# A change to a kernel

A Trainium2 kernel in raw Bass. Each change is traced through the code before it is run; then its result is given, and at the end why.

## The inputs

From the reference program:

~~~python
D_MODEL = 2048
BATCH = 1
SEQ = 256
DEPTH = 1
DEC_BATCH = 8
DEC_SEQ = 4
PAST_LEN = 2048
PAGE_SIZE = 128
N_HEADS = 8
HEAD_DIM = 128
ATTN_WIDTH = N_HEADS * HEAD_DIM
IDX_HEADS = 16
IDX_DIM = 64
TOPK_MAX = 256
CONV_WIDTH = D_MODEL // 2
CONV_K = 3
D_FF = 4 * D_MODEL
N_BUCKETS = 32
MAX_DISTANCE = 128
Q_BLOCK = 64
EPS = 1e-6
SPLITS = (ATTN_WIDTH, ATTN_WIDTH, ATTN_WIDTH,
          IDX_HEADS * IDX_DIM, IDX_DIM, IDX_HEADS,
          CONV_WIDTH, CONV_WIDTH, CONV_WIDTH,
          D_MODEL, D_MODEL)
N_IN = sum(SPLITS)
kernel_name = "hybrid_dsa_shortconv_gated_step"
_drawn_inputs = setup_inputs
def setup_inputs(seed: int = 0) -> dict:
    key = jax.random.key(seed)
    ks = jax.random.split(key, 20)
    n_pages = PAST_LEN // PAGE_SIZE
    n_pool = (DEC_BATCH * n_pages * 5) // 4
    nrm = lambda k, shape, scale: jax.random.normal(k, shape, jnp.float32) * scale
    page_table = jax.random.permutation(ks[0], n_pool)[:DEC_BATCH * n_pages].reshape(DEC_BATCH, n_pages).astype(jnp.int32)
    return {
        "x_prompt": nrm(ks[1], (BATCH, SEQ, D_MODEL), 1.0),
        "x_sample": nrm(ks[2], (DEC_BATCH, DEC_SEQ, D_MODEL), 1.0),
        "cache_k": nrm(ks[3], (DEPTH, n_pool, PAGE_SIZE, N_HEADS, HEAD_DIM), 1.0),
        "cache_v": nrm(ks[4], (DEPTH, n_pool, PAGE_SIZE, N_HEADS, HEAD_DIM), 1.0),
        "cache_kidx": nrm(ks[5], (DEPTH, n_pool, PAGE_SIZE, IDX_DIM), 1.0),
        "state_conv": nrm(ks[6], (DEPTH, DEC_BATCH, CONV_K - 1, CONV_WIDTH), 1.0),
        "page_table": page_table,
        "rel_bias": nrm(ks[7], (N_BUCKETS, N_HEADS), 0.1),
        "norm_mix_g": 1.0 + nrm(ks[8], (DEPTH, D_MODEL), 0.01),
        "w_in": nrm(ks[9], (DEPTH, D_MODEL, N_IN), D_MODEL ** -0.5),
        "conv_w": nrm(ks[10], (DEPTH, CONV_K, CONV_WIDTH), CONV_K ** -0.5),
        "w_pa": nrm(ks[11], (DEPTH, ATTN_WIDTH, D_MODEL), ATTN_WIDTH ** -0.5),
        "w_pb": nrm(ks[12], (DEPTH, CONV_WIDTH, D_MODEL), CONV_WIDTH ** -0.5),
        "w_o": nrm(ks[13], (DEPTH, D_MODEL, D_MODEL), D_MODEL ** -0.5),
        "norm_mlp_g": 1.0 + nrm(ks[14], (DEPTH, D_MODEL), 0.01),
        "w_mlp_in": nrm(ks[15], (DEPTH, D_MODEL, D_FF), D_MODEL ** -0.5),
        "w_mlp_out": nrm(ks[16], (DEPTH, D_FF, D_MODEL), D_FF ** -0.5),
        "norm_final_g": 1.0 + nrm(ks[17], (D_MODEL,), 0.01),
    }
def setup_inputs(seed=0):
    import zlib
    import numpy as np
    out = dict(_drawn_inputs(seed))
    spreads = {}
    factors = {'rel_bias': 42.596,
     'norm_mix_g': 3.937,
     'norm_mlp_g': 37.381,
     'norm_final_g': 31.854,
     'cache_k': 4.249,
     'cache_v': 4.803,
     'cache_kidx': 4.708}
    for name, (base, spread) in spreads.items():
        noise = np.random.default_rng([zlib.crc32(name.encode()), seed]).standard_normal(out[name].shape)
        drawn = base * np.exp(spread * noise) if base else spread * noise
        out[name] = __import__('jax').numpy.asarray(drawn.astype(out[name].dtype))
    for name, factor in factors.items():
        out[name] = (out[name] * factor).astype(out[name].dtype)
    return out
~~~

## The kernel

This version passes the check below. Parts that the changes do not touch are left out, as marked.

~~~python
from contextlib import ExitStack
import concourse.bass as bass
from concourse import mybir
ALU = mybir.AluOpType
ACT = mybir.ActivationFunctionType
F32 = mybir.dt.float32
I32 = mybir.dt.int32
F32R = mybir.dt.float32r
U32 = mybir.dt.uint32
AX_X = mybir.AxisListType.X
P = 128
D = 2048
KT = D // P
SEQ = 256
DB, DT = 8, 4
NS = DB * DT
TOK = SEQ + NS
H, HD = 8, 128
AW = H * HD
IH, ID = 16, 64
CW = 1024
CT = CW // P
DFF = 4 * D
# ... lines 24 to 26 left out
TOPK = 256
# ... lines 28 to 34 left out
EPS = 1e-6
# ... lines 36 to 38 left out
CN = 256
# ... lines 40 to 48 left out
KW = ID + IH
SEGS = [QI0, Q0, K0, V0, CX0, CC0, CB0]
# ... lines 51 to 53 left out
KP, VP = 15, 32
AP0 = VP
NEWKEY = 35
TAPS_AT = (46, 49, 52)
SHARED = range(4, 62)
# ... lines 59 to 66 stand in the diff
def dve_low(u):
    p, j = divmod(u, 8)
    return p < 2 or u == 8 * KP + 4 or KP < p < VP and j in ((1, 4, 6) if p < VP - 1 else (2, 6)) or VP <= p < VP + 8 and j % 2 == 1
def dve_lows(end):
    return sum(dve_low(u) for u in range(end))
def offsets(layout):
    at, out = 0, {}
# ... lines 74 to 77 left out
CP, CPW = offsets(CONST_P)
CE, CEW = offsets(CONST_E)
class Chain:
    def __init__(self, eng, sem):
        self.eng, self.sem, self.n, self.base = eng, sem, 0, None
    def __call__(self, ins):
        ins.then_inc(self.sem, 1)
        self.n += 1
        self.eng.wait_ge(self.sem, self.n if self.base is None else self.base + self.n)
    def enter(self, t, per, first=0):
        self.n -= first * per
        self.base, self.per, self.n0 = t * per, per, self.n
# ... lines 90 to 92 left out
        self.base = None
def build(nc, I, O):
    with ExitStack() as ctx:
        place = {}
        top = [-(-nc.sbuf_base // 64) * 64]
        def sb(name, shape, dt=F32, at=None):
            n = 4
            for d in shape[1:]:
                n *= d
            if at is None:
                at, top[0] = top[0], top[0] + -(-n // 32) * 32
            place[name] = at
            return nc.alloc_sbuf_tensor_at(name, shape, dt, offset=at)
        def view(t, a, shape, parts=P):
            n = 1
            for s in shape:
                n *= s
            v = t[0:parts, a:a + n]
            if len(shape) == 1:
                return v
            names = "abcd"[:len(shape)]
            return v.rearrange(f"p ({' '.join(names)}) -> p {' '.join(names)}", **dict(zip(names, shape)))
        wring = sb("wring", [P, RING, CK, CN])
        xT = sb("xT", [P, KT, TOK])
        hA = sb("hA", [P, KT, TOK])
        zB = sb("zB", [P, KT, TOK])
        G = sb("G", [P, 2 * KT * TOK])
        qT = sb("qT", [P, H, TOK])
        kT = sb("kT", [P, H, TOK])
        uv = sb("uv", [P, CT * (SEQ + 2) + CT * DB * 6])
# ... lines 123 to 128 left out
        cp = sb("cp", [P, CPW])
# ... lines 130 to 136 left out
        small = sb("small", [P, 64])
        rinv = sb("rinv", [P, TOK])
        gcol = sb("gcol", [P, 3 * KT + 3 * CT])
# ... lines 140 to 158 left out
        ones = sb("ones", [P, P])
        eps = sb("eps", [P, 1])
# ... lines 161 to 185 left out
        uH, uL = sb("uH", [P, KT, TOK], F32R, at=place["zB"]), sb("uL", [P, KT, TOK], F32R, at=place["G"] + 4 * KT * TOK)
        qiT, ccT = view(G, 0, [H, TOK]), view(G, 0, [CT, TOK])
        qi = [qiT[:, 2 * p:2 * p + 2, :] for p in range(4)]
        cbT = view(G, 2304, [CT, TOK])
        biasW = view(G, 4608, [H, SEQ])
        Vp = view(G, 6656, [2, AW])
# ... lines 192 to 201 stand in the diff
        Amat = view(scw, 1024, [DB, P], 2 * NS)
        Wc = view(zf, 4096, [DB, 2 * NS])
        wk = view(qf, 0, [KT, KW])
        wkh = sb("wkh", [P, KT, KW], F32R, at=place["knrep"])
        wkl = sb("wkl", [P, KT, KW], F32R, at=place["qT"])
        wiT = scw[0:IH, 0:TOK]
        ssq = small[:, 0:3]
        root3, half3 = small[:, 4:7], small[:, 8:11]
        sqj = (hA[:].rearrange("p a b -> p (a b)")[:, 0:D], hA[:].rearrange("p a b -> p (a b)")[:, D:2 * D])
# ... lines 211 to 216 stand in the diff
        rlp = sb("rlp", [P, 4, 3 * P], at=place["knrep"])
        vT = view(uv, 0, [H, TOK])
        up = view(uv, 0, [CT, SEQ + 2])
        us = view(uv, CT * (SEQ + 2), [CT, DB, 6])
# ... lines 221 to 226 left out
        def const(name, rows=P):
            where, t = (CP, cp) if name in CP else (CE, ce)
            a, n = where[name]
            return t[0:rows, a:a + n]
# ... lines 231 to 237 stand in the diff
            "win_evac chunk_used vl_pool vl_dve ptf_ready ptw_read newpos_read rbk_ready qn_turned qn_copied q_wide rows_ready oneb_ready oneb_turned oneb_copied "
            "bias_done bias_copied wh_piece cc_evac "
            "pscore_done pscore_relu pscore_acc kp_turned kp_copied sscore_done sscore_relu scomb_done scomb_added "
            "nat_done nat_copied vn_out kn_out comb_ready spread_done pads_zero "
# ... lines 242 to 248 stand in the diff
        ks = [ctx.enter_context(nc.semaphore(f"rows_in{i}")) for i in range(RK)]
        pages_in = [ctx.enter_context(nc.semaphore(f"pages_in{i}")) for i in range(DB)]
        xt_in = [ctx.enter_context(nc.semaphore(f"xt_in{i}")) for i in range(len(XT_PIECES))]
        scratch = nc.dram_tensor("bias_scratch", [H, P * (TW + 1)], F32, kind="Internal").ap()
        NPAIR = 4 * len(SEGS) + 16
        UNIT = 8
        C_MIX = UNIT * NPAIR
        C_WO = C_MIX + 16
        C_MLP = C_WO + 16
# ... lines 258 to 262 left out
                eng.wait_ge(S["vl_dve"], d)
        def low_done(eng, u):
            if dve_low(u):
# ... lines 266 to 271 stand in the diff
                eng.wait_ge(S["cc_evac"], min(n - 20, 4))
        block = ctx.enter_context(nc.Block())
        @block.sync
        def _(eng):
            def load(out, name, pair, a, k, sem):
                src = I[name][bass.ds(pair, 1), :, a * CN:(a + k) * CN].rearrange("o p n -> p (o n)")
# ... lines 278 to 283 left out
            def x_part(i):
                a, b = XT_PIECES[i]
                eng.dma_start(xT[:, a:b, :].rearrange("p k n -> p (k n)"), I["x_t"][:, a * TOK:b * TOK]).then_inc(xt_in[i], 16)
            eng.dma_start(gcol[:], I["gains"]).then_inc(S["gains_in"], 16)
# ... lines 288 to 294 left out
            for i in range(4):
                lows_done(eng, 2 * i + 2)
                load(raw[i], "w_in", 1, CK // 2 * i, CK // 2, ld[i])
                if i == 1:
                    eng.dma_start(xs, I["x_sample"]).then_inc(S["xs_in"], 16)
                    eng.dma_start(xin[:, 0, :], I["x_prompt"][0:P, :]).then_inc(S["x_in"], 16)
                elif i == 3:
                    eng.dma_start(wk, I["w_kiwi"].rearrange("p (k n) -> p k n", k=KT)).then_inc(S["wk_in"], 16)
                    eng.dma_start(xin[:, 1, :], I["x_prompt"][P:SEQ, :]).then_inc(S["x1_in"], 16)
            with nc.allow_non_contiguous_dma(reason="128 page numbers, turned"):
                eng.dma_start(ptT[:], I["page_table"].rearrange("b g -> g b")).then_inc(S["ptT_in"], 16)
            eng.dma_start(ce, I["const_e"]).then_inc(S["early_in"], 16)
            win(2)
            eng.dma_start(cp[:, P:], I["const_p"][:, P:]).then_inc(S["consts_in"], 16)
            eng.dma_start(rb[:], I["rel_bias"]).then_inc(S["rb_in"], 16)
            eng.dma_start(rbs[1:NB, :], I["rel_bias"][0:NB - 1, :]).then_inc(S["small_in"], 16)
            eng.dma_start(rbr[:].rearrange("p a b -> p (a b)"),
                          I["rel_bias"][0:DT, :].rearrange("(o a) b -> o (a b)", o=1).to_broadcast([P, DT * H])).then_inc(S["small_in"], 16)
            for t in range(DT):
                eng.dma_start(pti[t:NS:DT, :], I["page_table"]).then_inc(S["small_in"], 16)
# ... lines 315 to 328 left out
            eng.wait_ge(S["chunk_used"], C_MIX)
            eng.dma_start(xT[:].rearrange("p k n -> p (k n)"), I["x_t"]).then_inc(S["x_back"], 16)
            with eng.Fori(1, 4) as t:
                turn2(mix_chunks(t), t * 4 - 1)
# ... lines 333 to 339 stand in the diff
                          t * 4 + (C_MLP - C_MIX + 32 * f - 1))
# ... lines 341 to 353 stand in the diff
                return PM[r0:r0 + rows, i, a:a + n]
            def transpose(out, in_):
                n = in_.shape[0]
                return pe.transpose(out, in_, cp[0:n, 0:n])
            def win_half(p, half, after=None):
                if half == 0 and p >= 2:
                    evac_done(pe, p - 1)
                for j in range(4):
                    low_done(pe, UNIT * p + 4 * half + j)
                    if p == 0:
                        pe.wait_ge(S["gl_ready"], CK * half + 2 * j + (1 if half + j == 0 else 2))
# ... lines 365 to 367 left out
                    for o, n in (((0, 0), (1, 0), (0, 1), (1, 1)) if p + half + j == 0 else ((0, 0), (0, 1), (1, 0), (1, 1))):
                        if p + half + j == 0 and (o, n) == (0, 1):
                            pe.wait_ge(S["gl_ready"], 2)
# ... lines 371 to 383 left out
            def product3(i, split, b0, rhs, k0, first, last, high=None):
                pe.wait_ge(S["wl_ready"], split)
                rh, rl_ = rhs
                for o in range(2):
                    for k in range(CK):
                        wh, wl = (w[:, k, o * P:o * P + P] for w in (WH[:, i % 2] if high is None else high, WL[:, i % 2]))
                        out = bank(b0 + o, 0, TOK)
                        pe.matmul(out, wh, rh[:, k0 + k, :], start=(first and k == 0), stop=False)
                        pe.matmul(out, wh, rl_[:, k0 + k, :], start=False, stop=False)
# ... lines 393 to 399 stand in the diff
                        if first:
                            if i == 0 and relu is not None:
                                pe.wait_ge(S["relu_raw"], relu)
                                pe.wait_ge(before, m0 - 4)
                            else:
                                pe.wait_ge(before, m0 - 1 if i == 0 else m0)
                            if norm is not None and i < 2:
# ... lines 407 to 436 stand in the diff
                for o in range(2):
                    out = bank(2 + o, 0, TOK)
                    for k in range(CK):
                        wh, wl = (w[:, 1, k, o * P:o * P + P] for w in (WH, WL))
# ... lines 441 to 457 stand in the diff
                    m = pe.matmul(bank(4, 0, TOK), ones[:], sacc[:, j, :], start=(j == 0), stop=(j == 1))
                m.then_inc(S["sumsq"], 1)
            tok_tiles = ((0, P), (P, P), (SEQ, NS))
            pe.wait_ge(S["consts_set"], 3)
            for i in range(WARM):
                pe.matmul(bank(7, 0, P), ones[:], ones[:], start=True, stop=True)
            def rwide():
                pe.wait_ge(S["diag_ready"], 1)
                for q, (a, n) in enumerate(tok_tiles):
                    m = pe.matmul(bank(5, a, n), ones[:], dg[:, q, 0:n], start=True, stop=True)
                m.then_inc(S["rwide_done"], 1)
# ... lines 469 to 515 left out
            def scores_at(half):
                def after(j):
                    at = 4 * half + j
# ... lines 519 to 525 left out
            def turn_keys(b):
                pe.wait_ge(pages_in[b], 16)
                for c in range(2):
                    at = 2 * b + c
                    if at >= 2:
                        pe.wait_ge(S["kp_copied"], at - 1)
# ... lines 532 to 674 left out
            def prompt_logits(h):
# ... lines 676 to 678 left out
                pe.matmul(bank(4, P, SEQ), qT[:, h, P:SEQ], kT[:, h, 0:SEQ], start=True, stop=True).then_inc(S["plog_done"], 1)
# ... lines 680 to 686 left out
            def prompt_out(h):
# ... lines 688 to 691 left out
                pe.matmul(bank(7, P, P), Vp[:, 1, h * HD:h * HD + HD], pT[:, SEQ:3 * P], start=False, stop=True).then_inc(S["po_done"], 1)
            def tops(j):
                if j == 3:
                    pe.wait_ge(S["nat_copied"], 8)
                    pe.wait_ge(S["soft_ready"], 1)
                    transpose(bank(4, 0, P, H), small[:, 0:H]).then_inc(S["soft_turned"], 1)
            def sums(j):
# ... lines 699 to 701 left out
                elif j == 3:
                    pe.wait_ge(S["soft_ready"], 3)
                    pe.matmul(bank(5, 0, H), const("b4"), small[:, 16:16 + H], start=True, stop=True).then_inc(S["soft_turned"], 1)
# ... lines 705 to 717 left out
            def values_at(p, half):
                def after(j):
                    v = UNIT * (p - VP) + 4 * half + j
                    if v == 1:
                        pe.wait_ge(S["sp_ready"], 1)
                        pe.wait_ge(S["vn_in"], 16 * DT)
# ... lines 724 to 755 left out
            with pe.Fori(1, 4) as t:
                mix_turn(t, False)
            wide(C_WO, (YH, YL), S["res_add"], 0, S["yl_ready"], 8)
            for f in range(DFF // D):
                wide(C_MLP + 32 * f, (XH, XL), S["yl_ready"], 8 * (f + 1), S["res_add"], 8 * (f + 1),
# ... lines 761 to 766 stand in the diff
                return PM[r0:r0 + rows, i, a:a + n]
            def copy(out, in_, **kw):
                return act.activation(out, in_, ACT.Copy, **kw)
            act.dma_start(cp[:, 0:P], I["const_p"][:, 0:P]).then_inc(S["ident_in"], 16)
            def gain_pair(w):
                act.wait_ge(S["res_add"], w + 1)
# ... lines 773 to 775 left out
            def root(n, b):
                act.wait_ge(S["sumsq"], n)
                act.activation(rinv[:], bank(b, 0, TOK), ACT.Sqrt, bias=eps[:, 0:1], scale=1.0 / D).then_inc(S["rms_ready"], 1)
# ... lines 779 to 788 left out
            def highs(end):
                for u in range(split[0], min(end, C_MIX)):
# ... lines 791 to 796 left out
                    copy(VH[:, u % 4], raw[u // 2 % 4][:, 2 * (u % 2):2 * (u % 2) + 2, :]).then_inc(S["vh_ready"], 1)
# ... lines 798 to 800 left out
            def gain_high(k):
                act.wait_ge(xt_in[sum(a <= k for a, _ in XT_PIECES) - 1], 16)
                copy(uH[:, k, :], xT[:, k, :], scale=gcol[:, k:k + 1]).then_inc(S["gh_ready"], 1)
            def high_x(k):
                act.wait_ge(S["hx_ready"], k + 1)
                copy(hH[:, k, :], bank(6 + k % 2, 0, TOK)).then_inc(S["hh_ready"], 1)
# ... lines 807 to 815 left out
            act.activation(sqj[0][0:NS], xs, ACT.Square, accum_out=ssq[0:NS, 2:3]).then_inc(S["ssq_act"], 1)
            highs(UNIT + 8)
            act.wait_ge(S["wk_in"], 16)
            copy(wkh[:], wk).then_inc(S["wkh_ready"], 1)
            act.wait_ge(S["x1_in"], 16)
            act.wait_ge(S["ssq_act"], 1)
            act.activation(sqj[0], xin[:, 1, :], ACT.Square, accum_out=ssq[:, 1:2]).then_inc(S["ssq_act"], 1)
            act.wait_ge(S["ssq_act"], 2)
            act.wait_ge(S["ssq_dve"], 1)
            act.activation(root3, ssq, ACT.Sqrt, bias=eps[:, 0:1], scale=1.0 / D).then_inc(S["rms_ready"], 1)
            highs(2 * UNIT + 3)
            act.wait_ge(S["rwide_done"], 1)
            copy(rinv[:], bank(5, 0, TOK)).then_inc(S["rinv_copied"], 1)
            highs(2 * UNIT + 4)
            wis = float(ID) ** -0.5 * float(IH) ** -0.5
            for k in range(KT):
# ... lines 832 to 834 left out
                if k == 8:
                    act.wait_ge(S["win_turned"], 1)
                    copy(wiN[:, 0:2, :], bank(4, 0, 2 * IH), scale=wis).then_inc(S["wi_copied"], 1)
                    for r in (0, NS):
                        copy(wiN[r:r + NS, 2, :], bank(4, 2 * IH, IH, NS), scale=wis).then_inc(S["wi_copied"], 1)
            act.wait_ge(S["kiwi_copied"], 3)
            act.dma_start(O["kidx_prompt"], kiT[0:ID, 0:SEQ]).then_inc(S["kept_out"], 16)
            act.dma_start(O["kidx_sample"], kiT[0:ID, SEQ:TOK]).then_inc(S["kept_out"], 16)
            def table_out():
                act.wait_ge(S["tab_done"], 1)
                copy(table, bank(6, 0, TW)).then_inc(S["tab_copied"], 1)
                act.wait_ge(S["tab_copied"], 1)
                act.dma_start(scratch.rearrange("h (r a w) -> (h r) a w", r=P // H, w=TW + 1)[:, :, 0:TW],
                              table.unsqueeze(1).to_broadcast([P, H, TW])).then_inc(S["tab_out"], 16)
            def evac(p, out, func=ACT.Copy):
                highs(UNIT * p + 12)
                act.wait_ge(S["chunk_used"], UNIT * p + UNIT)
                act.activation(out, PM[:, 2 * (p % 2):2 * (p % 2) + 2, 0:TOK], func).then_inc(S["win_evac"], 1)
# ... lines 853 to 862 left out
            copy(Wc.rearrange("p a b -> p (a b)"), bank(0, 0, 2 * DB * NS)).then_inc(S["wc_copied"], 1)
# ... lines 864 to 912 left out
            def rows_copy(n):
# ... lines 914 to 925 left out
                elif n == 7:
                    act.dma_start(O["v_sample"], vn).then_inc(S["vn_out"], 16)
                    act.wait_ge(S["state_in"], 16)
                    copy(us[:, :, :, 0:2], stT).then_inc(S["nat_copied"], 1)
            for p in range(12, 28):
# ... lines 931 to 934 left out
                elif p == KP + 2:
                    highs(UNIT * p + 8)
                    act.wait_ge(S["bias_done"], 1)
                    copy(lgb.rearrange("p u h -> p (u h)"), bank(5)).then_inc(S["bias_copied"], 1)
                    act.dma_start(stT.rearrange("p i b j -> p (i b j)"), I["state_conv"]).then_inc(S["state_in"], 16)
                    act.wait_ge(S["win_evac"], 12)
                    act.dma_start(O["k_prompt"].rearrange("p (h s) -> p h s", h=H), kT[:, :, 0:SEQ]).then_inc(S["kept_out"], 16)
# ... lines 942 to 946 left out
                if p == 26:
                    highs(UNIT * p + 8)
                    act.wait_ge(S["ul_ready"], 1)
                    act.dma_start(O["conv_prompt"], ulp.rearrange("p i j -> p (i j)")).then_inc(S["u_out"], 16)
                    act.dma_start(O["conv_sample"], uls.rearrange("p i b j -> p (i b j)")).then_inc(S["u_out"], 16)
# ... lines 952 to 958 left out
                if p in (KP + 5, KP + 6):
                    name, rows = ("k_sample", knrep) if p == KP + 5 else ("v_sample", vnrep)
# ... lines 961 to 967 left out
            def prompt_turned(h):
# ... lines 969 to 971 left out
                copy(pT[:], bank(5, 0, 3 * P)).then_inc(S["pt_copied"], 1)
            def prompt_copied(h):
                act.wait_ge(S["po_done"], h + 1)
                copy(zB[:, h, 0:SEQ], bank(7, 0, SEQ)).then_inc(S["po_copied"], 1)
            def prompt_exp(h):
                act.wait_ge(S["pmax_ready"], h + 1)
                for i, (a, b) in enumerate(((0, P), (P, 3 * P))):
                    act.activation(lps[h % 2][:, a:b], lps[h % 2][:, a:b], ACT.Exp, bias=qstep[:, i:i + 1],
                                   accum_out=qstep[:, 2 + i:3 + i]).then_inc(S["pexp_done"], 1)
# ... lines 981 to 989 left out
            for p in range(VP, AP0 + H + 1):
                h = p - AP0
                if p == VP + UNITS // UNIT:
                    highs(UNIT * p + 5)
                    act.wait_ge(S["unit_summed"], UNITS + 1)
                    copy(osb, bank(6, 0, 2 * P)).then_inc(S["o_copied"], 1)
# ... lines 996 to 1010 left out
                if p == VP + UNITS // UNIT:
                    act.wait_ge(S["ot_done"], 1)
                    copy(zB[:, 0:H, SEQ:TOK], bank(6, 0, H * NS).rearrange("p (h n) -> p h n", h=H)).then_inc(S["ot_copied"], 1)
            act.wait_ge(S["kept_out"], 64)
            act.activation(XH[:, 0:CT, :], zB[:, CT:KT, :], ACT.Copy).then_inc(S["xh_ready"], 1)
# ... lines 1016 to 1018 left out
            act.activation(XH[:, CT:KT, :], zB[:, 0:H, :], ACT.Copy).then_inc(S["xh_ready"], 1)
            for p in range(AP0 + H + 2, NPAIR - 1):
                gate(p)
            highs(C_MIX)
            def high(c):
                n = c - C_MIX
# ... lines 1025 to 1045 stand in the diff
            act.wait_ge(ld[0], 16 * (NPAIR + 1))
            for i in range(4):
                copy(W0H[:, 2 * i:2 * i + 2, :], wring[:, 0, 2 * i:2 * i + 2, :]).then_inc(S["wh_piece" if i < 3 else "wh_ready"], 1)
            gate(43)
            next_high(C_MIX + 1)
            for n in range(8):
# ... lines 1052 to 1054 left out
                copy(YH[:, 2 * n:2 * n + 2, :], GA[:, 2 * n:2 * n + 2, :]).then_inc(S["yh_ready"], 1)
# ... lines 1056 to 1061 left out
            for f in range(DFF // D):
                for w in range(8):
# ... lines 1064 to 1067 left out
                    next_high(C_MLP + 32 * f + 2 * w + 3)
                    act.wait_ge(S["relu_raw"], n + 1)
                    act.activation(YH[:, 2 * w:2 * w + 2, :], tr[:, w % 2], ACT.Square).then_inc(S["yh_ready"], 1)
# ... lines 1071 to 1090 stand in the diff
            def bank(i, a=0, n=512, rows=P, r0=0):
                return PM[r0:r0 + rows, i, a:a + n]
            dve.memset(ones[:], 1.0).then_inc(S["consts_set"], 1)
            dve.memset(eps[:], EPS).then_inc(S["consts_set"], 1)
            dve.memset(ssq, 1.0).then_inc(S["consts_set"], 1)
# ... lines 1096 to 1105 left out
            for k in range(KT):
                dve.wait_ge(S["gh_ready"], k + 1)
                dve.scalar_tensor_tensor(out=uL[:, k, :], in0=xT[:, k, :], scalar=gcol[:, k:k + 1], in1=uH[:, k, :],
                                         op0=ALU.mult, op1=ALU.subtract).then_inc(S["gl_ready"], 1)
# ... lines 1110 to 1113 left out
            dve.tensor_tensor_reduce(sqj[1], xin[:, 0, :], xin[:, 0, :], 1.0, 0.0, ALU.mult, ALU.add, ssq[:, 0:1]).then_inc(S["ssq_dve"], 1)
# ... lines 1115 to 1120 left out
            dve.wait_ge(S["rms_ready"], 1)
# ... lines 1122 to 1128 left out
            m.then_inc(S["diag_ready"], 1)
            def evac_raw(p):
                dve.wait_ge(S["chunk_used"], UNIT * p + UNIT)
                dve.tensor_tensor(qi[p], PM[:, 2 * (p % 2):2 * (p % 2) + 2, 0:TOK],
                                  rinv[:].unsqueeze(1).to_broadcast([P, 2, TOK]), ALU.mult).then_inc(S["win_evac"], 1)
            def norm_x(k):
                dve.scalar_tensor_tensor(out=bank(6 + k % 2, 0, TOK), in0=xT[:, k, :], scalar=gcol[:, k:k + 1], in1=bank(5, 0, TOK),
                                         op0=ALU.mult, op1=ALU.mult).then_inc(S["hx_ready"], 1)
# ... lines 1137 to 1139 left out
            dve.wait_ge(S["rinv_copied"], 1)
# ... lines 1141 to 1165 left out
            def inverse(n):
                dve.wait_ge(S["rms_ready"], n + 1)
# ... lines 1168 to 1178 left out
            dve.wait_ge(S["small_in"], 16 * (DT + 2))
# ... lines 1180 to 1265 left out
            gt, first = scw[0:NS, 0:TOPK], scw[0:NS, TOPK:2 * TOPK]
# ... lines 1267 to 1341 left out
            turn = 20
# ... lines 1343 to 1379 left out
                        dve.tensor_copy(uls, us[:, :, :, 4:6]).then_inc(S["ul_ready"], 1)
# ... lines 1381 to 1403 left out
            def spread(ring, col):
                dve.tensor_tensor(sp[:, ring], const("s32").unsqueeze(1).to_broadcast([P, H, NS]), col, ALU.mult).then_inc(S["sp_ready"], 1)
# ... lines 1406 to 1409 left out
            def prompt_row(h):
# ... lines 1411 to 1419 left out
                dve.tensor_reduce(qstep[:, 1:2], lp[:, P:3 * P], AX_X, ALU.max, negate=True).then_inc(S["pmax_ready"], 1)
# ... lines 1421 to 1442 left out
            dve.wait_ge(S["u_out"], 32)
# ... lines 1444 to 1471 left out
            def low(i, n):
                dve.wait_ge(S["wh_ready"], n)
                dve.tensor_tensor(WL[:, i % 2], wring[:, i % 2], WH[:, i % 2], ALU.subtract).then_inc(S["wl_ready"], 1)
# ... lines 1475 to 1483 left out
            with dve.Fori(0, 4) as t:
                step.enter(t, 2)
                for n in range(2):
                    ga, gb = (g[:, bass.ds(t * 4 + 2 * n, 2), :] for g in (GA, GB))
                    dve.wait_ge(S["chunk_used"], t * 4 + (C_MIX + 2 * n + 1))
                    dve.tensor_tensor(gb, gb, PM[:, 4 * n:4 * n + 2, 0:TOK], ALU.mult)
                    low(0, t * 4 + (2 * n + 3))
                    dve.wait_ge(S["chunk_used"], t * 4 + (C_MIX + 2 * n + 2))
                    step(dve.tensor_tensor(ga, ga, PM[:, 4 * n + 2:4 * n + 4, 0:TOK], ALU.mult))
                    dve.tensor_tensor(ga, ga, gb, ALU.add).then_inc(S["mix_sum"], 1)
                    low(1, t * 4 + (2 * n + 4))
                    dve.wait_ge(S["yh_ready"], t * 2 + (n + 1))
                    yh, yl = (g[:, bass.ds(t * 4 + 2 * n, 2), :] for g in (YH, YL))
                    dve.tensor_tensor(yl, ga, yh, ALU.subtract).then_inc(S["yl_ready"], 1)
                step.leave(4)
            def residual(base):
# ... lines 1500 to 1521 stand in the diff
                if w:
                    gain_low(w - 1)
                dve.wait_ge(S["chunk_used"], C_WO + 2 * w + 2)
                x2 = xT[:, 2 * w:2 * w + 2, :]
                dve.tensor_tensor(x2, x2, PM[:, 2 * (w % 2):2 * (w % 2) + 2, 0:TOK], ALU.add).then_inc(S["res_add"], 1)
                low(1, 2 * w + (C_WO - C_MIX + 4))
            gain_low(7)
            for f in range(DFF // D):
                base = C_MLP + 32 * f
                def relu_pair(t, i, root=False):
# ... lines 1532 to 1534 left out
                    dve.wait_ge(S["chunk_used"], t * 4 + (base + 2 * i + 2))
                    dve.scalar_tensor_tensor(out=tr[:, i], in0=PM[:, 2 * i:2 * i + 2, 0:TOK], scalar=0.0,
                                             in1=rinv[:].unsqueeze(1).to_broadcast([P, 2, TOK]),
                                             op0=ALU.max, op1=ALU.mult).then_inc(S["relu_raw"], 1)
                    dve.wait_ge(S["relu_raw"], t * 2 + (8 * f + i + 1))
# ... lines 1540 to 1547 left out
                with dve.Fori(0 if f else 1, 4) as t:
                    step.enter(t, 2, 0 if f else 1)
                    for i in range(2):
                        relu_pair(t, i)
                    step.leave(4)
# ... lines 1553 to 1593 stand in the diff
                pool.wait_ge(S["prow_ready"], 1)
                if b >= 4:
                    pool.wait_ge(S["chunk_used"], UNIT * RAW)
                pool.indirect_dma_start(out=rawk[b].rearrange("p a b -> p (a b)"), out_offset=None, in_=I["cache_kidx"],
# ... lines 1598 to 1626 left out
                    pool.wait_ge(S["nat_done"], 8)
                    pool.memset(up[:, :, 0:2], 0.0).then_inc(S["pads_zero"], 1)
            for v in range(0, UNITS - RK):
# ... lines 1630 to 1637 stand in the diff
                        pool.wait_ge(S["sq_sum"], n0 + w)
                    m = pool.tensor_tensor(sq2 if w else sacc, x2, x2, ALU.mult)
                    if w:
                        m.then_inc(S["sq_made"], 1)
                        pool.wait_ge(S["sq_made"], n0 // 8 * 7 + w)
                        m = pool.tensor_tensor(sacc, sacc, sq2, ALU.add)
# ... lines 1644 to 1652 stand in the diff
    p, n32 = np.arange(P), np.arange(NS)
    c = {}
    c["ident"] = np.eye(P)
    rs = np.zeros((P, 4, P))
# ... lines 1657 to 1689 left out
    k = np.arange(SEQ)
    c["causal"] = np.concatenate([p[:, None] >= p[None, :], P + p[:, None] >= k[None, :]], 1)
    pack = lambda lay: np.ascontiguousarray(np.concatenate([np.asarray(c[n], f) for n, _ in lay], 1))
# ... lines 1693 to 1703 stand in the diff
_TURNED = {"k_prompt": ((P, H, SEQ), (2, 1, 0)), "kidx_prompt": ((ID, SEQ), (1, 0)), "kidx_sample": ((ID, NS), (1, 0)),
           "conv_prompt": ((P, CT, 2), (2, 1, 0)), "conv_sample": ((P, CT, DB, 2), (2, 3, 1, 0))}
def in_tiles(w):
    rows, cols = w.shape
    kt = min(rows // P, KT)
    t = w.reshape(rows // (kt * P), kt, P, cols // CN, CN).transpose(0, 3, 2, 1, 4)
    return t.reshape(-1, P, kt * CN)
def kernel(**inputs):
# ... lines 1712 to 1715 left out
    arrays, I = {}, {}
    w_in = inputs["w_in"][0]
    inputs = dict(inputs)
    inputs["w_kiwi"] = w_in[:, KI0:KI0 + KW].reshape(KT, P, -1).transpose(1, 0, 2)
    inputs["w_in"] = in_tiles(np.concatenate([w_in[:, c:c + 4 * CN] for c in SEGS] + [w_in[:, GA0:]], 1))
# ... lines 1721 to 1726 left out
    for name, shape in _SHAPES.items():
        arrays[name] = np.ascontiguousarray(inputs[name]).reshape(shape)
    arrays["const_p"], arrays["const_e"] = constants()
# ... lines 1730 to 1738 stand in the diff
~~~

## The check

Each version is built for the chip and then run in the instruction-level simulator with its race detector on. The run must end, and the outputs must be finite and agree with the reference within bounds. A version can fail by a data race, a semaphore race, a deadlock, NaN or inf, wrong values, a read of memory that it has not written, or a refusal by the build. The simulator fills memory that was never written with NaN and refuses most reads of bytes that still belong to an earlier tile. The race detector takes semaphore waits and drains, with what follows from them, as order. Queue order serves between TensorE's matmuls and transposes, except in the row-tile case below; on another engine it does not order a compute instruction's write after an earlier compute instruction's read, whatever the distance. It also counts as data races, when nothing orders them, two engines on one PSUM bank and 32-partition quadrant, reads included; two matmuls from different row tiles of one tiling mode into one bank and quadrant; and two Pool instructions in which different Q7 cores both read or both write the same 16 partitions, the cores being counted from each operand's start partition. A wait on an engine's compute instruction covers its earlier compute instructions. Most reads of SBUF or PSUM bytes last written under another tensor's name are refused, padding included.

## Change 1, to the kernel above

~~~diff
--- before.py
+++ after.py
@@ -59,8 +59,9 @@
 TOPS_AT = (6, 9, 12, 15, 18, 21)
 RAW = 3
 PICK = 1
-Y_PIECES = ((0, 512), (512, 1024), (1024, D))
+Y_PIECES = ((0, 2), (2, 5), (5, 9), (9, 13), (13, 16))
 WARM = 12
+Y_TILES = (0, P, TOK - P)
 XT_PIECES = ((0, 2), (2, 4), (4, 8), (8, 12), (12, 16))
 def unit_end(n):
     return 8 * KP + 4 + 2 * n - n // 16
@@ -192,10 +193,7 @@
         lgb = view(G, 8704, [UNITS, H])
         onebT = zf[:, 0:NB * UNITS]
         GA, GB = view(G, 0, [KT, TOK]), view(G, KT * TOK, [KT, TOK])
-        gfin = view(G, 0, [D])
-        sqy = view(G, D, [6, 2 * P])
-        ynat, ysam = sb("ynat", [P, 2, D], at=place["qT"]), sb("ysam", [P, D], at=place["uv"])
-        ssy = small[:, 16:43].rearrange("p (n w) -> p n w", n=3)
+        yT = sb("yT", [P, KT, TOK], at=place["qT"])
         rawk = ([view(kvf, 1024 * b, [8, P]) for b in range(4)] + [view(G, 6144 + 1024 * b, [8, P]) for b in range(3)]
                 + [view(zf, 2048, [8, P])])
         kiP = view(zf, 0, [2, PAST // 2])
@@ -211,6 +209,7 @@
         ce = kf[:, 0:CEW]
         tr = view(zf, 0, [2, 2, TOK])
         sq2, sacc, trq = zB[:, 4:6, :], zB[:, 6:8, :], zB[:, 8:10, :]
+        sqe = zB[:, 10:12, :]
         stT = view(zf, 0, [CT, DB, 2])
         table = view(uv, 0, [TW])
         rl, rln = view(uv, 0, [2, 2, 512]), uv[0:ID, 2048:2048 + NS]
@@ -231,7 +230,7 @@
         PM = ctx.enter_context(nc.psum_tensor("PM", [P, 8, 512], F32))
         S = {n: ctx.enter_context(nc.semaphore(n)) for n in (
             "x_in consts_in early_in wk_in rb_in small_in gains_in state_in qs_copied snew_done snew_relu "
-            "gh_ready gl_ready hx_ready diag_ready rwide_done rinv_copied sumsq rms_ready yv_ready ya_ready yp_ready gfin_in "
+            "gh_ready gl_ready hx_ready diag_ready rwide_done rinv_copied sumsq rms_ready yv_ready "
             "ssq_dve ssq_act wkh_ready wkl_ready wi_copied win_turned "
             "kiwi_done kiwi_copied  kept_out amat_ready wc_turned wc_copied "
             "tab_done tab_copied tab_out kn_in vn_in bias_in consts_set early_free "
@@ -242,7 +241,7 @@
             "plog_done plog_read pmax_ready pexp_done pprob_ready pt_turned pt_copied po_done po_copied "
             "unit_read unit_made unit_act conv_done soft_ready soft_turned lg_shifted lg_exp "
             "sp_ready unit_summed o_copied ot_done ot_copied "
-            "ul_ready u_out res_add relu_raw y_turned y_copied y_squared ssy_sum root_ready y_out "
+            "ul_ready u_out res_add relu_raw yg_ready y_squared ssy_sum root_ready y_out "
             "ptT_in ptT_ready prow_sum prow_ready wh_ready wl_ready xh_ready xl_ready yh_ready yl_ready mix_sum dve_step "
             "w_first xs_in x1_in sq_sum sq_made ident_in x_back hh_ready hl_ready vh_ready").split()}
         ld = [ctx.enter_context(nc.semaphore(f"weights_in{i}")) for i in range(RING)]
@@ -266,6 +265,10 @@
                 eng.wait_ge(S["vl_dve"], dve_lows(u + 1))
             else:
                 eng.wait_ge(S["vl_pool"], u + 1 - dve_lows(u))
+        def y_piece(eng, n):
+            a, b = Y_PIECES[n]
+            eng.wait_ge(S["yv_ready"], n + 1)
+            eng.dma_start(O["y_t"][:, a * TOK:b * TOK], yT[:, a:b, :].rearrange("p k n -> p (k n)")).then_inc(S["y_out"], 16)
         def evac_done(eng, n):
             eng.wait_ge(S["win_evac"], n - min(max(n - 20, 0), 4))
             if n > 20:
@@ -333,7 +336,6 @@
             with eng.Fori(0, 4) as t:
                 turn2([("w_o", t * 2 + i // 2, CK * (i % 2)) for i in range(4)], t * 4 + (C_WO - C_MIX - 1))
             eng.wait_ge(S["yl_ready"], 8)
-            eng.dma_start(gfin, I["norm_final_g"].to_broadcast([P, D])).then_inc(S["gfin_in"], 16)
             for f in range(DFF // D):
                 with eng.Fori(0, 4) as t:
                     turn2([("w_mlp_in", t * 2 + (8 * f + i // 2), CK * (i % 2)) for i in range(4)],
@@ -341,13 +343,9 @@
                 with eng.Fori(0, 4) as t:
                     turn2([("w_mlp_out", t * 2 + (8 * f + i // 2), CK * (i % 2)) for i in range(4)],
                           t * 4 + (C_MLP - C_MIX + 32 * f + 16 - 1))
-            for n, (a, b) in enumerate(Y_PIECES):
-                if n == 2:
-                    eng.wait_ge(S["yp_ready"], 1)
-                    eng.dma_start(O["y_sample"][:, 0:512], ysam[0:NS, 0:512]).then_inc(S["y_out"], 16)
-                eng.wait_ge(S["yv_ready"], n + 1)
-                eng.dma_start(O["y_prompt"][0:P, a:b], ynat[:, 0, a:b]).then_inc(S["y_out"], 16)
-            eng.wait_ge(S["y_out"], 112)
+            for n in range(0, len(Y_PIECES), 2):
+                y_piece(eng, n)
+            eng.wait_ge(S["y_out"], 16 * len(Y_PIECES))
         @block.tensor
         def _(pe):
             def bank(i, a=0, n=512, rows=P, r0=0):
@@ -393,7 +391,7 @@
                         m = pe.matmul(out, wl, rh[:, k0 + k, :], start=False, stop=(last and k == CK - 1))
                 m.then_inc(S["chunk_used"], 1)
             def wide(base, rhs, done, n0, before, m0, norm=None, relu=None, last=False):
-                def turn(t, first, sums=False):
+                def turn(t, first, sums=False, final=False):
                     for i in range(4):
                         if sums and i == 1:
                             sum_parts(1)
@@ -407,30 +405,15 @@
                                 pe.wait_ge(S["xl_ready"], norm + 4 * (i + 1))
                         elif i % 2 == 0:
                             pe.wait_ge(done, t * 2 + (n0 + i // 2 - 1))
-                        if last and t == 3 and i == 3:
+                        if final and i == 3:
                             last_product(base - C_MIX + 16, rhs)
                         else:
                             product3(i, t * 4 + (base - C_MIX + i + 1), 2 * (i // 2), rhs, CK * (i % 2), i % 2 == 0, i % 2 == 1)
-                        if last and i % 2 == 0 and 2 * t + i // 2:
-                            turn_y(2 * t + i // 2 - 1)
                 turn(0, True, norm is not None)
+                with pe.Fori(1, 3 if last else 4) as t:
+                    turn(t, False)
                 if last:
-                    for t in range(1, 4):
-                        turn(t, False)
-                else:
-                    with pe.Fori(1, 4) as t:
-                        turn(t, False)
-            def turn_y(w):
-                pe.wait_ge(S["res_add"], 8 * (DFF // D) + w + 1)
-                if w >= 2:
-                    pe.wait_ge(S["y_copied"], w - 1)
-                b = 4 + 2 * (w % 2)
-                for q in range(2):
-                    for e in range(2):
-                        transpose(bank(b, 2 * P * q + P * e, P), xT[:, 2 * w + e, q * P:q * P + P])
-                for e in range(2):
-                    m = transpose(bank(b + 1, P * e, P, NS), xT[:, 2 * w + e, SEQ:TOK])
-                m.then_inc(S["y_turned"], 1)
+                    turn(3, False, final=True)
             def last_product(split, rhs):
                 pe.wait_ge(S["wl_ready"], split)
                 rh, rl_ = rhs
@@ -441,17 +424,20 @@
                         pe.matmul(out, wh, rh[:, CK + k, :], start=False, stop=False)
                         pe.matmul(out, wh, rl_[:, CK + k, :], start=False, stop=False)
                         m = pe.matmul(out, wl, rh[:, CK + k, :], start=False, stop=(k == CK - 1))
-                        if o == 1 and k == 4:
-                            turn_half(0)
                     m.then_inc(S["chunk_used"], 1)
-                turn_half(1)
-            def turn_half(e):
-                pe.wait_ge(S["res_add"], 8 * (DFF // D) + 8 + e)
-                if e == 0:
-                    pe.wait_ge(S["y_copied"], 6)
-                for q in range(2):
-                    transpose(bank(6, 2 * P * q + P * e, P), xT[:, KT - 2 + e, q * P:q * P + P])
-                transpose(bank(7, P * e, P, NS), xT[:, KT - 2 + e, SEQ:TOK]).then_inc(S["y_turned"], 1)
+            def token_sums():
+                pe.wait_ge(S["sq_sum"], 15)
+                for n, sq in enumerate((sacc[:, 0, :], sacc[:, 1, :], sqe[:, 0, :], sqe[:, 1, :])):
+                    if n >= 2:
+                        pe.wait_ge(S["y_squared"], n - 1)
+                    for q, a in enumerate(Y_TILES):
+                        m = pe.matmul(bank(4 + q, 0, 1), sq[:, a:a + P], ones[:, 0:1], start=(n == 0), stop=(n == 3))
+                m.then_inc(S["ssy_sum"], 1)
+            def spread_roots():
+                pe.wait_ge(S["root_ready"], 1)
+                for q, (a, n) in enumerate(tok_tiles):
+                    m = pe.matmul(bank(7, a, n), root3[:, q:q + 1].to_broadcast([P, P]), cp[:, P - n:P], start=True, stop=True)
+                m.then_inc(S["rwide_done"], 1)
             def sum_parts(n):
                 pe.wait_ge(S["sq_sum"], 8 * n)
                 for j in range(2):
@@ -761,6 +747,8 @@
                      None if f else 2)
                 wide(C_MLP + 32 * f + 16, (YH, YL), S["res_add"], 8 * (f + 1), S["yl_ready"], 8 * (f + 2),
                      relu=8 * f + 7, last=(f == DFF // D - 1))
+            token_sums()
+            spread_roots()
         @block.scalar
         def _(act):
             def bank(i, a=0, n=512, rows=P, r0=0):
@@ -1025,21 +1013,11 @@
                 act.wait_ge(ld[n % 2], 16 * (NPAIR + n // 2 + 1))
                 act.wait_ge(S["chunk_used"], c - 1)
                 copy(WH[:, n % 2], wring[:, n % 2]).then_inc(S["wh_ready"], 1)
-            def squares(w):
-                act.wait_ge(S["y_turned"], w + 1)
-                if w >= 2:
-                    act.wait_ge(S["y_squared"], w - 1)
-                b = 4 + 2 * (w % 2)
-                for n, (at, a, rows) in enumerate(((b, 0, P), (b, 2 * P, P), (b + 1, 0, NS))):
-                    m = act.activation(sqy[0:rows, 3 * (w % 2) + n, :], bank(at, a, 2 * P, rows), ACT.Square, accum_out=ssy[0:rows, n, w:w + 1])
-                m.then_inc(S["y_squared"], 1)
-            def half_squares(e):
-                act.wait_ge(S["y_turned"], 8 + e)
-                if e == 0:
-                    act.wait_ge(S["y_squared"], 6)
-                for q in range(2):
-                    m = act.activation(sqy[:, 3 + q, P * e:P * e + P], bank(6, 2 * P * q + P * e, P), ACT.Square, accum_out=ssy[:, q, 7 + e:8 + e])
-                m.then_inc(S["y_squared"], 1)
+            def y_gain(k):
+                copy(yT[:, k, :], xT[:, k, :], scale=gcol[:, 2 * KT + k:2 * KT + k + 1]).then_inc(S["yg_ready"], 1)
+            def y_square(e):
+                act.wait_ge(S["res_add"], 8 * (DFF // D) + 8 + e)
+                act.activation(sqe[:, e, :], xT[:, KT - 2 + e, :], ACT.Square).then_inc(S["y_squared"], 1)
             def next_high(c):
                 if c < C_MLP + 32 * (DFF // D):
                     high(c)
@@ -1071,20 +1049,18 @@
                 for w in range(8):
                     next_high(C_MLP + 32 * f + 16 + 2 * w + 2)
                     if f == DFF // D - 1 and w:
-                        squares(w - 1)
+                        act.wait_ge(S["res_add"], 8 * (DFF // D) + w)
+                        y_gain(2 * w - 2)
+                        y_gain(2 * w - 1)
                     next_high(C_MLP + 32 * f + 16 + 2 * w + 3)
-            for e in range(2):
-                half_squares(e)
+            y_square(0)
+            y_gain(KT - 2)
+            y_square(1)
             act.wait_ge(S["ssy_sum"], 1)
-            act.activation(root3, ssq, ACT.Sqrt, bias=eps[:, 0:1], scale=1.0 / D).then_inc(S["rms_ready"], 1)
-            act.wait_ge(S["root_ready"], 1)
-            act.wait_ge(S["y_copied"], 8)
-            for n, (a, b) in enumerate(((0, 512), (512, D))):
-                copy(ynat[:, 1, a:b], ynat[:, 1, a:b], scale=root3[:, 1:2]).then_inc(S["ya_ready"], 1)
-                act.wait_ge(S["ya_ready"], n + 1)
-                act.dma_start(O["y_prompt"][P:SEQ, a:b], ynat[:, 1, a:b]).then_inc(S["y_out"], 16)
-            act.wait_ge(S["yv_ready"], 4)
-            act.dma_start(O["y_sample"][:, 512:D], ysam[0:NS, 512:D]).then_inc(S["y_out"], 16)
+            act.activation(root3, PM[:, 4:7, 0], ACT.Sqrt, bias=eps[:, 0:1], scale=1.0 / D).then_inc(S["rms_ready"], 1)
+            y_gain(KT - 1)
+            for n in range(1, len(Y_PIECES), 2):
+                y_piece(act, n)
         @block.vector
         def _(dve):
             step = Chain(dve, S["dve_step"])
@@ -1500,22 +1476,12 @@
                 with dve.Fori(0, 4) as t:
                     for i in range(2):
                         residual_pair(base, t, i)
-            def residual_pair(base, t, i, ahead=True, y=None):
-                if ahead:
-                    low(0, t * 4 + (base - C_MIX + 2 * i + 3))
-                if y is not None:
-                    y_out(y)
+            def residual_pair(base, t, i):
+                low(0, t * 4 + (base - C_MIX + 2 * i + 3))
                 dve.wait_ge(S["chunk_used"], t * 4 + (base + 2 * i + 2))
                 x2 = xT[:, bass.ds(t * 4 + 2 * i, 2), :]
                 dve.tensor_tensor(x2, x2, PM[:, 2 * i:2 * i + 2, 0:TOK], ALU.add).then_inc(S["res_add"], 1)
-                if ahead:
-                    low(1, t * 4 + (base - C_MIX + 2 * i + 4))
-            def y_out(w):
-                dve.wait_ge(S["y_squared"], w + 1)
-                b, c = 4 + 2 * (w % 2), slice(2 * P * w, 2 * P * w + 2 * P)
-                dve.tensor_tensor(ynat[:, :, c], bank(b).rearrange("p (q n) -> p q n", q=2),
-                                  gfin[:, c].unsqueeze(1).to_broadcast([P, 2, 2 * P]), ALU.mult)
-                dve.tensor_tensor(ysam[0:NS, c], bank(b + 1, 0, 2 * P, NS), gfin[0:NS, c], ALU.mult).then_inc(S["y_copied"], 1)
+                low(1, t * 4 + (base - C_MIX + 2 * i + 4))
             dve.wait_ge(S["x_back"], 16)
             for w in range(8):
                 low(0, 2 * w + (C_WO - C_MIX + 3))
@@ -1553,41 +1519,25 @@
                 dve.wait_ge(S["res_add"], 8 * (f + 1))
                 if f < DFF // D - 1:
                     residual(base + 16)
-            dve.wait_ge(S["gfin_in"], 16)
-            step(dve.memset(small[:, 0:64], 1.0))
             base = C_MLP + 32 * (DFF // D) - 16
             for w in range(7):
-                residual_pair(base, w // 2, w % 2, True, w - 1 if w else None)
-            y_out(6)
+                residual_pair(base, w // 2, w % 2)
             for e in range(2):
                 k = KT - 2 + e
-                c, h = slice(P * k, P * k + P), slice(P * e, P * e + P)
                 dve.wait_ge(S["chunk_used"], base + 16 + e)
                 dve.tensor_tensor(xT[:, k, :], xT[:, k, :], PM[:, 2 + e, 0:TOK], ALU.add).then_inc(S["res_add"], 1)
-                dve.wait_ge(S["y_turned"], 8 + e)
-                step(dve.tensor_copy(sqy[0:NS, 5, h], bank(7, P * e, P, NS)))
-                step(dve.tensor_tensor_reduce(sqy[0:NS, 2, h], sqy[0:NS, 5, h], sqy[0:NS, 5, h], 1.0, 0.0,
-                                              ALU.mult, ALU.add, ssy[0:NS, 2, 7 + e:8 + e]))
-                dve.tensor_tensor(ysam[0:NS, c], sqy[0:NS, 5, h], gfin[0:NS, c], ALU.mult)
-                dve.wait_ge(S["y_squared"], 8 + e)
-                if e:
-                    dve.tensor_reduce(ssq, ssy, AX_X, ALU.add).then_inc(S["ssy_sum"], 1)
-                m = dve.tensor_tensor(ynat[:, :, c], bank(6).rearrange("p (q n) -> p q n", q=2)[:, :, h],
-                                      gfin[:, c].unsqueeze(1).to_broadcast([P, 2, P]), ALU.mult)
-                if e:
-                    m.then_inc(S["y_copied"], 1)
             dve.wait_ge(S["ssy_sum"], 1)
+            step(dve.tensor_scalar(half3, PM[:, 4:7, 0], -0.5 / D, -0.5 * EPS, ALU.mult, ALU.add))
             dve.wait_ge(S["rms_ready"], 3)
-            step(dve.tensor_scalar(half3, ssq, -0.5 / D, -0.5 * EPS, ALU.mult, ALU.add))
             step(dve.reciprocal(root3, root3))
             step(dve.tensor_tensor(half3, half3, root3, ALU.mult))
             step(dve.tensor_tensor(half3, half3, root3, ALU.mult))
             dve.scalar_tensor_tensor(out=root3, in0=half3, scalar=1.5, in1=root3, op0=ALU.add, op1=ALU.mult).then_inc(S["root_ready"], 1)
-            dve.wait_ge(S["root_ready"], 1)
-            dve.wait_ge(S["y_copied"], 8)
+            dve.wait_ge(S["rwide_done"], 2)
             for a, b in Y_PIECES:
-                dve.tensor_scalar(ynat[:, 0, a:b], ynat[:, 0, a:b], root3[:, 0:1], None, ALU.mult).then_inc(S["yv_ready"], 1)
-            dve.tensor_scalar(ysam[0:NS, 512:D], ysam[0:NS, 512:D], root3[0:NS, 2:3], None, ALU.mult).then_inc(S["yv_ready"], 1)
+                dve.wait_ge(S["yg_ready"], b)
+                dve.tensor_tensor(yT[:, a:b, :], yT[:, a:b, :], bank(7, 0, TOK).unsqueeze(1).to_broadcast([P, b - a, TOK]),
+                                  ALU.mult).then_inc(S["yv_ready"], 1)
         @block.gpsimd
         def _(pool):
             def page(b):
@@ -1630,8 +1580,8 @@
                 lows(UNIT * VP + v + 5)
                 gather(UNITS + RK + v)
             lows(C_MIX)
-            def square_pairs(before, n0):
-                for w in range(8):
+            def square_pairs(before, n0, end=8):
+                for w in range(end):
                     pool.wait_ge(S["res_add"], before + w + 1)
                     x2 = xT[:, 2 * w:2 * w + 2, :]
                     if w:
@@ -1644,9 +1594,7 @@
                     m.then_inc(S["sq_sum"], 1)
             pool.wait_ge(S["mix_sum"], 8)
             square_pairs(0, 0)
-            pool.wait_ge(S["root_ready"], 1)
-            pool.wait_ge(S["y_copied"], 8)
-            pool.tensor_scalar(ysam[0:NS, 0:512], ysam[0:NS, 0:512], root3[0:NS, 2:3], None, ALU.mult).then_inc(S["yp_ready"], 1)
+            square_pairs(8 * (DFF // D), 8, 7)
 def constants():
     import numpy as np
     f = np.float32
@@ -1693,11 +1641,11 @@
     return pack(CONST_P), pack(CONST_E)
 _SHAPES = {"x_prompt": (SEQ, D), "x_sample": (NS, D), "cache_k": (POOL * PS, AW), "cache_v": (POOL * PS, AW),
            "cache_kidx": (POOL * 8, PS // 8 * ID), "state_conv": (P, CT * DB * 2), "page_table": (DB, NPG), "rel_bias": (NB, H),
-           "x_t": (P, KT * TOK), "norm_final_g": (1, D), "gains": (P, 3 * KT + 3 * CT), "w_kiwi": (P, KT * KW), "w_in": (4 * len(SEGS) + 16, P, KT * CN),
+           "x_t": (P, KT * TOK), "gains": (P, 3 * KT + 3 * CT), "w_kiwi": (P, KT * KW), "w_in": (4 * len(SEGS) + 16, P, KT * CN),
            "w_pa": (8, P, CT * CN), "w_pb": (8, P, CT * CN), "w_o": (8, P, KT * CN),
            "w_mlp_in": (32, P, KT * CN), "w_mlp_out": (32, P, KT * CN)}
-_OUTS = [("y_prompt", (SEQ, D), (1, SEQ, D)), ("y_sample", (NS, D), (DB, DT, D)),
-         ("k_prompt", (P, H * SEQ), (1, 1, SEQ, H, HD)), ("v_prompt", (SEQ, AW), (1, 1, SEQ, H, HD)),
+_Y_OUTS = [("y_prompt", (SEQ, D), (1, SEQ, D)), ("y_sample", (NS, D), (DB, DT, D))]
+_OUTS = [("k_prompt", (P, H * SEQ), (1, 1, SEQ, H, HD)), ("v_prompt", (SEQ, AW), (1, 1, SEQ, H, HD)),
          ("kidx_prompt", (ID, SEQ), (1, 1, SEQ, ID)), ("conv_prompt", (P, CT * 2), (1, 1, 2, CW)),
          ("k_sample", (NS, AW), (1, DB, DT, H, HD)), ("v_sample", (NS, AW), (1, DB, DT, H, HD)),
          ("kidx_sample", (ID, NS), (1, DB, DT, ID)), ("conv_sample", (P, CT * DB * 2), (1, DB, 2, CW))]
@@ -1730,9 +1678,12 @@
     for name, a in arrays.items():
         I[name] = nc.dram_tensor(name, a.shape, mybir.dt.from_np(a.dtype), kind="ExternalInput").ap()
     O = {name: nc.dram_tensor("out_" + name, shape, F32, kind="ExternalOutput").ap() for name, shape, _ in _OUTS}
+    O["y_t"] = nc.dram_tensor("out_y_t", (P, KT * TOK), F32, kind="ExternalOutput").ap()
     build(nc, I, O)
     r = run(nc, [arrays], core_ids=[0])
     got = {name: r.results[0]["out_" + name] for name, _, _ in _OUTS}
+    y = r.results[0]["out_y_t"].reshape(P, KT, TOK).transpose(2, 1, 0).reshape(TOK, D)
+    got["y_prompt"], got["y_sample"] = np.ascontiguousarray(y[0:SEQ]), np.ascontiguousarray(y[SEQ:TOK])
     for name, (shape, axes) in _TURNED.items():
         got[name] = np.ascontiguousarray(got[name].reshape(shape).transpose(axes))
-    return tuple(got[name].reshape(shape) for name, _, shape in _OUTS)
+    return tuple(got[name].reshape(shape) for name, _, shape in _Y_OUTS + _OUTS)
~~~

### Trace

1. The hunks, in order.
- Constants: `Y_PIECES` now counts k-tiles; `Y_TILES = (0, 128, 160)`.
- Buffers: `gfin`, `sqy`, `ynat`, `ysam`, `ssy` go. `yT` [P,16,288] lies at `place["qT"]`; `sqe = zB[:, 10:12, :]`.
- Semaphores: six go, `yg_ready` comes.
- Sync: `y_piece` for n = 0, 2, 4; final wait `y_out >= 80`; the `gfin` load goes.
- PE: the last `wide` becomes `Fori(1, 3)` plus a static turn 3. `token_sums` writes banks 4 to 6, `spread_roots` bank 7.
- ACT: `y_gain`, `y_square`, a Sqrt from `PM[:, 4:7, 0]`, pieces 1 and 3.
- DVE: `y_out` and the `small` memset go; `half3` is read from PSUM; `yT` is scaled by bank 7.
- Pool: a second call, `square_pairs(32, 8, 7)`.
- Host: output `y_t`, transposed back.

2. Does `yT` fit? It takes 16·288·4 = 18432 bytes. `qT` and `kT` take 8·288·4 = 9216 each and are adjacent, so it covers exactly those two. ACT is the writer, and it passed `act.wait_ge(S["kept_out"], 64)` long before, which covers the `kT` store. All 16 k-tiles are written under the name `yT` before any read.

3. `res_add` counts. The `w_o` stage gives 8, and f = 0, 1, 2 give 24 more, so 32. The last stage gives pair w = 33 + w for w = 0..6, then 40 and 41.
- ACT at w = 1 waits for 33 and reads tiles 0 and 1. At w = 7 it waits for 39 and reads tiles 12 and 13.
- `y_square(0)` waits for 40 (tile 14) and `y_square(1)` for 41 (tile 15). `y_gain(14)` and `y_gain(15)` follow those waits.
- `yg_ready` counts tiles in order, so `>= b` covers tiles below b, up to 16. The `y_out` total is 5·16 = 80.

4. Deadlock at the new ACT wait? At w = 1, `res_add` 33 needs DVE's `low(0, n+3)`, whose high is chunk base+2. ACT issues it at `2 * w + 2` with w = 0. It also needs `chunk_used >= base+2`, which PE reaches from earlier splits. At w = 7, pair 6 needs the high of chunk base+14, issued at w = 6. No cycle forms. The tail runs `sq_sum` → `ssy_sum` → `rms_ready` 3 → `root_ready` → `rwide_done` 2 → `yv_ready`. `y_gain(15)` precedes ACT's `y_piece` waits, so that closes too.

5. Pool counters. In the first call `sq_sum` reaches 8 and `sq_made` 7. In the second call, w = 1 waits for `sq_sum >= 9` and `sq_made >= 8//8*7 + 1 = 8`. w = 6 waits for 14 and 13, and `sq_sum` ends at 15, matching `pe.wait_ge(S["sq_sum"], 15)`.
- Is the overwrite of `sacc` at w = 0 ordered after `sum_parts(1)` read it? The wait on `res_add >= 33` follows later `chunk_used` increments from PE, so it is.
- `trq = zB[:, 8:10]` and `tr` (elements 0 to 1152) do not touch rows 4 to 8 or 10 to 12.

6. Values of `token_sums`. Each column has its own bank, with `start` at n = 0, so no group clears another's bits. `sacc` rows 0 and 1 hold tiles 0 to 13, and `sqe` holds 14 and 15. Column 2 covers tokens 160 to 287, so the sample tokens sit on partitions 96 to 127. In `spread_roots`, q = 2 uses `cp[:, 96:128]` of the identity and selects those partitions. The three bank 7 groups write disjoint columns and do not accumulate. All 128 partitions of `root3` are written, so dropping the memset leaves no unwritten read. The layout of `gains` columns 32 to 47 is in lines left out. The Trainium skill does not say whether a stationary operand with a zero column step is accepted.

7. Who reads banks 4 to 6 after `ssy_sum`? Two engines do.
- ACT: `act.wait_ge(S["ssy_sum"], 1)`, then `act.activation(root3, PM[:, 4:7, 0], ACT.Sqrt, ...).then_inc(S["rms_ready"], 1)`.
- DVE: `dve.wait_ge(S["ssy_sum"], 1)`, then `step(dve.tensor_scalar(half3, PM[:, 4:7, 0], ...))`, and only then `dve.wait_ge(S["rms_ready"], 3)`.

In the passing code both read `ssq` in SBUF, and the DVE read came after the `rms_ready` wait. The change moves the operand into PSUM and lifts the read above that wait.

8. Does any line order the two reads?
- ACT after DVE: ACT's waits before the Sqrt are `res_add` 40, `res_add` 41 and `ssy_sum`. The increment to 41 comes from the add issued before the `tensor_scalar`, so it does not cover it. `dve_step` is waited on by DVE alone in the printed lines.
- DVE after ACT: `ssy_sum` follows `y_squared >= 2`, which covers ACT only up to `y_square(1)`, before the Sqrt. `rms_ready` 3 comes from the Sqrt itself and is waited for too late.

Both instructions are released by one increment and span banks 4, 5, 6 on all four quadrants. The Trainium skill, "PSUM — Partial Sum Buffer", states that a ScalarE read and a VectorE read on one bank and quadrant collide. The check counts that pair as a data race, reads included.

9. Remaining accesses.
- `root3`: DVE's reciprocal follows `rms_ready >= 3`, and PE reads after `root_ready`.
- Bank 7: DVE reads after `rwide_done >= 2`. The earlier `rwide` gave 1.
- Banks 4 to 7 before the new matmuls: their last readers in the mix stage are covered through later `wl_ready` waits.
- `yT`: ACT writes, DVE waits on `yg_ready`, and the DMA waits on `yv_ready`.
- `xT`: ACT and Pool only read it after `res_add`.
- Banks 0 to 3: turn 3 keeps `pe.wait_ge(done, t * 2 + (n0 + i // 2 - 1))`. With n0 = 32 and t = 3 that is 37 and 38, which frees each bank pair.

10. Weighing. Counts, layout and values close, and no cycle was found. The broadcast stationary operand and the strided PSUM view are open at build time, but no printed rule refuses them. The unordered ACT and DVE reads of banks 4 to 6 exist on every schedule, since no semaphore joins them. The forecast is a data race, reported as a PSUM bank conflict at the final norm.

Verdict before the run: it fails with a data race (chance of passing: 6 in 100).

### Result

The version failed with a data race.

~~~text
PsumBankConflict: PSUM bank conflict (core 0): Activation READ(PM) and the earlier DVE READ(PM) both use PSUM bank 4, partitions 0-31, and nothing orders them: the earlier instruction is DVE instruction #1151 and engine Activation is only synchronized with DVE instructions through #1150.
Prior Instruction I-15993 : DVE TensorScalarPtr wait:S[ssy_sum]>=1 out=[dt.float32@small_71_set+8:[[64, 128], [1, 3]]] in=[dt.float32@PM_set+2048:[[4096, 128], [512, 3]], -0.000244140625, -0.0000005] op0=AluOpType.mult reverse0=False op1=AluOpType.add reverse1=False apply_transpose=False is_tensor_scalar_addr=False is_scalar_tensor_tensor=False is_tensor_tensor_scan=False negate_second_output=False  update:S[dve_step]++1
Current Instruction I-13804 : ACT Activation wait:S[ssy_sum]>=1 out=[dt.float32@small_71_set+4:[[64, 128], [1, 3]]] in=[dt.float32@PM_set+2048:[[4096, 128], [512, 3]], dt.float32@eps_93_set:[[1, 128], [1, 1]], 0.00048828125, 0] func=ActivationFunctionType.Sqrt  update:S[rms_ready]++1
  Fi
~~~

## Trying a fix

Steps 7 and 8 found it: DVE instruction #1151 is the half3 tensor_scalar, Activation is synchronized only through #1150, and both read bank 4 after ssy_sum. The repair must order these reads; restoring the rms_ready wait before the DVE read does so for banks 4 to 6.

~~~diff
--- before.py
+++ after.py
@@ -1528,6 +1528,6 @@
                 dve.tensor_tensor(xT[:, k, :], xT[:, k, :], PM[:, 2 + e, 0:TOK], ALU.add).then_inc(S["res_add"], 1)
             dve.wait_ge(S["ssy_sum"], 1)
+            dve.wait_ge(S["rms_ready"], 3)
             step(dve.tensor_scalar(half3, PM[:, 4:7, 0], -0.5 / D, -0.5 * EPS, ALU.mult, ALU.add))
-            dve.wait_ge(S["rms_ready"], 3)
             step(dve.reciprocal(root3, root3))
             step(dve.tensor_tensor(half3, half3, root3, ALU.mult))
~~~

The Sqrt itself raises rms_ready to 3, so the DVE read now follows the ACT read in all three banks. The Sqrt needs only ssy_sum and earlier work, hence no cycle, and no count changes. Bank 7 is written after root_ready, which follows both reads. What remains is a later fault that the first one hid, in the spread roots, the gains columns or the turned output; the printed indices agree, so that risk is small. Chance of passing: 88 in 100.

The patched version passed the check.

The run confirms the order of the two reads in the simulator (the patched version was not run on a chip). The patch cures the fault and keeps the turned output and the sums on PE; it gives up only the overlap of `half3` with the Sqrt. The kept `ssy_sum` wait is implied by `rms_ready` 3. For the `gains` columns, the forecast's "the printed indices agree" goes too far: their host layout is left out.

## Why change 1 failed

The check's rule decides it, and the Trainium skill, "PSUM — Partial Sum Buffer", has the same: no two engines unordered in one bank and 32-partition quadrant, reads included. Before the change both operands were `ssq` in SBUF, and DVE read after ACT's Sqrt. A chip would be harmed where the reads overlap: the same page reports a collision error and mostly wrong data for colliding readers (not run for this kernel).

The trace in hindsight. Steps 7 and 8 decided it, and they hold. Step 1 miscounts the semaphores: five go (`ya_ready`, `yp_ready`, `gfin_in`, `y_turned`, `y_copied`), not six, which changes nothing in the verdict. Step 2 says that all 16 k-tiles of `yT` are written before any read. The waits give this tile by tile: DVE may scale the first piece once `yg_ready` is 2 and `rwide_done` is 2, before `y_gain(15)` has finished. Step 9 names only mix-stage readers for banks 4 to 7 and leaves out that `sum_parts` writes bank 4 after the mix stage.

The patched version keeps every other line and passes the check. That settles, for the build and the simulator only, the doubts of steps 6 and 10: the broadcast stationary operand, the strided PSUM view and `gains` columns 32 to 47.

Left-out lines carried parts of step 2 (earlier readers of `qT`), step 5 (earlier users of the `zB` rows), step 6 (the `gains` layout) and step 9 (the call of `root`, whose printed body increments `rms_ready`, and earlier readers of banks 4 to 7). The trace named no second fault, and the run showed none.

To carry over. When a change moves an operand that ScalarE and VectorE both read from SBUF into PSUM, or lifts such a read above a wait, check that, where the two reads share a bank and quadrant, one is ordered after the other's completion, directly or through other waits. A shared wait on the producing matmul does not order the two readers of a bank and quadrant.
